# A change to a kernel

A Trainium2 kernel in Tile. Each change is traced through the code before it is run; then its result is given, and at the end why.

## The inputs

From the reference program:

~~~python
D_MODEL = 1024
BATCH = 1
SEQ = 256
DEPTH = 1
HEAD_DIM = 64
DSA_GROUPS = ((128, 1), (512, 4), (2048, 16))
DSA_HEADS_PER_GROUP = 4
DSA_HEADS = DSA_HEADS_PER_GROUP * len(DSA_GROUPS)
MOBA_HEADS = 8
MOBA_BLOCK = 256
MOBA_TOPK = 3
MOBA_Q_CHUNK = 64
D_FF = ((8 * D_MODEL // 3 + 127) // 128) * 128
DSA_WIDTH = DSA_HEADS * HEAD_DIM
MOBA_WIDTH = MOBA_HEADS * HEAD_DIM
DSA_OUT = DSA_HEADS_PER_GROUP * HEAD_DIM
IN_WIDTH = 3 * DSA_WIDTH + 3 * MOBA_WIDTH + 2 * D_MODEL
EPS = 1e-6
NEG = -1e30
f32 = jnp.float32
MLA_HEADS = 8
MLA_NOPE_DIM = 64
MLA_ROPE_DIM = 32
MLA_QK_DIM = MLA_NOPE_DIM + MLA_ROPE_DIM
MLA_V_DIM = 64
MLA_WIDTH = MLA_HEADS * MLA_V_DIM
MLA_Q_RANK = 384
MLA_KV_RANK = 256
ROPE_THETA = 10000.0
Q_BLOCK = 128
GLA_HEADS = 4
GLA_DV = D_MODEL // 2
GLA_DK = GLA_DV // 2
GLA_HEAD_K = GLA_DK // GLA_HEADS
GLA_HEAD_V = GLA_DV // GLA_HEADS
GLA_GATE_RANK = 16
GLA_GATE_TAU = 16.0
GLA_CHUNK = 64
D_FF_2 = -(-8 * D_MODEL // (3 * 256)) * 256
def setup_inputs(seed=0):
    out = dict(first_inputs(seed))
    for name, value in second_inputs(seed + 1).items():
        if name != "x":
            out[name + "_2"] = value
    return out
def setup_inputs(seed=0):
    import zlib
    import numpy as np
    out = dict(_drawn_inputs(seed))
    spreads = {}
    factors = {'norm_ffn1': 4.603,
     'norm_mix': 5.305,
     'norm_ffn2': 5.871,
     'ln_mix_2': 3.692,
     'mla_norm_cq_2': 8.0,
     'mla_norm_ckv_2': 8.0,
     'gla_b_gate_2': 4.179,
     'gla_norm_2': 8.0,
     'ln_ffn_2': 12.385,
     'final_norm_2': 8.064}
    for name, (base, spread) in spreads.items():
        noise = np.random.default_rng([zlib.crc32(name.encode()), seed]).standard_normal(out[name].shape)
        drawn = base * np.exp(spread * noise) if base else spread * noise
        out[name] = __import__('jax').numpy.asarray(drawn.astype(out[name].dtype))
    for name, factor in factors.items():
        out[name] = (out[name] * factor).astype(out[name].dtype)
    return out
~~~

## The kernel

This version passes the check below. Parts that the changes do not touch are left out, as marked.

~~~python
import math
from contextlib import ExitStack
import numpy as np
import concourse.bass as bass
import concourse.tile as tile
from concourse import mybir
from concourse._compat import with_exitstack
import concourse._compat as _compat
def _warn_once_fixed(msg, *args, **kwargs):
    kwargs.pop("level", None)
_compat.warn_once_per_call_stack = _warn_once_fixed
_compat.log.warn_once_per_call_stack = _warn_once_fixed
# ... lines 13 to 21 left out
OP = mybir.AluOpType
AX = mybir.AxisListType
P = 128
S = 256
D = 1024
DFF = 2816
BIG = 1e30
EPS = 1e-6
RAW_BUFS = 4
HL_BUFS = 10
HL_LAG = 2
SLOTS = 34
# ... lines 34 to 48 stand in the diff
         "b": (6.283203125, -1.7814338207244873e-05, -3.4824552130885422e-09)}
INV_FREQ = (1.0, 0.5623413324356079, 0.3162277638912201, 0.17782793939113617, 0.10000000149011612,
            0.05623412877321243, 0.03162277862429619, 0.017782794311642647, 0.009999999776482582,
            0.005623413249850273, 0.003162277862429619, 0.0017782794311642647,
            0.0010000000474974513, 0.000562341301701963, 0.0003162277862429619,
            0.00017782794020604342)
class WeightStream:
    def __init__(self, nc, raw_pool, hl_pool):
        self.nc, self.raw_pool, self.hl_pool = nc, raw_pool, hl_pool
        self.raws, self.subs, self.index = [], [], {}
        self.raw_tile, self.split_tile = {}, {}
        self.ndma = self.nsplit = self.ndone = 0
        self.hold = False
    def add(self, key, w, k0, nk, c0, ncol, kbase=0, raw=2048):
        per = 1
        while per * 2 * ncol <= 1024:
            per *= 2
        chunk = max(per, raw // (per * ncol) * per)
        for r0 in range(0, nk, chunk):
            rn = min(chunk, nk - r0)
            self.raws.append((w, k0 + r0, rn, c0, ncol))
            for s0 in range(r0, r0 + rn, per):
                n = min(per, r0 + rn - s0)
                for k in range(n):
                    self.index[key, kbase + s0 + k] = (len(self.subs), k)
                self.subs.append((len(self.raws) - 1, s0 - r0, n, s0 + n == r0 + rn))
    def pump(self, upto=None):
        while True:
# ... lines 77 to 87 left out
    def _dma(self, i):
        w, k0, nk, c0, ncol = self.raws[i]
        t = self.raw_pool.tile([P, nk, ncol], F32, name=f"wr{i}", tag="wr", bufs=RAW_BUFS)
        src = w[k0 * P:(k0 + nk) * P, c0:c0 + ncol].rearrange("(a p) c -> p a c", p=P)
        self.nc.sync.dma_start(t, src)
        self.raw_tile[i] = t
    def _split(self, i):
# ... lines 95 to 99 left out
        self.nc.scalar.activation(hi, raw, AF.Copy)
        self.nc.vector.tensor_tensor(lo, raw, hi.bitcast(F32), op=OP.subtract)
        self.split_tile[i] = (hi, lo)
        if last:
            del self.raw_tile[r]
# ... lines 105 to 108 left out
    def free(self, key, k):
        i, j = self.index[key, k]
        if j == self.subs[i][2] - 1:
            assert i == self.ndone, (key, k, i, self.ndone)
            del self.split_tile[i]
# ... lines 114 to 122 left out
def tile_hybrid_mla_gla(ctx: ExitStack, tc: tile.TileContext, a, out, stop=None):
    nc = tc.nc
    consts = ctx.enter_context(tc.tile_pool(name="consts", bufs=1))
# ... lines 126 to 135 left out
    def slot(shape, dt=F32):
        return slots.tile(shape, dt, name=nm("s"), tag="s", bufs=SLOTS)
    def tiny(n, dt=F32):
        return small.tile([P, n], dt, name=nm("t"), tag="t", bufs=24, padded_shape=[P, 16])
    def bank(tag):
        return psum.tile([P, 512], F32, name=nm("p"), tag=tag,
                         bufs={"gu": 3, "acc": 5}[tag])
    def mm3(acc, xh, xl, wh, wl, start, stop):
        nc.tensor.matmul(acc, xh, wh, start=start, stop=False)
        nc.tensor.matmul(acc, xh, wl, start=False, stop=False)
        nc.tensor.matmul(acc, xl, wh, start=False, stop=stop)
    ws = WeightStream(nc, raw_pool, hl_pool)
    w = {k: (v[0] if len(v.shape) == 3 else v) for k, v in a.items()}
    FFC = [(c, min(512, DFF - c)) for c in range(0, DFF, 512)]
    def plan_ffn(g, u, d, first=False):
        nchunk = len(FFC)
        def down(c):
            c0, wd = FFC[c]
            ws.add(d, w[d], c0 // P, wd // P, 0, D, c0 // P)
        for c, (c0, wd) in enumerate(FFC):
            for m in (g, u):
                if first and c == 0 and m == g:
                    for k, n in ((0, 2), (2, 2), (4, 4)):
                        ws.add((m, c), w[m], k, n, c0, wd, k)
                else:
                    ws.add((m, c), w[m], 0, 8, c0, wd)
# ... lines 162 to 164 left out
    def plan_a(name, c0, wd):
        ws.add((name, c0), w[name], 0, w[name].shape[0] // P, c0, wd)
    def plan_rows(name):
        ws.add(name, w[name], 0, w[name].shape[0] // P, 0, w[name].shape[1])
    def plan_halves(*names):
        for name in names:
            for n in range(2):
                ws.add((name, n), w[name], 0, w[name].shape[0] // P, n * 512, 512)
    plan_ffn("ffn1_gate", "ffn1_up", "ffn1_down", True)
    QA, KA, VA, QB, KB, VB, GA = 0, 768, 1536, 2304, 2816, 3328, 3840
    for c0, wd in ((VA, 512), (VB, 512), (VA + 512, 256),
                   (QB, 512), (KB, 512), (QA, 512), (QA + 512, 256), (KA, 512), (KA + 512, 256),
                   (GA, 512), (GA + 512, 512), (GA + 1024, 512), (GA + 1536, 512)):
        plan_a("w_in", c0, wd)
# ... lines 179 to 182 left out
    for c0, wd in ((CQ, 384), (GV, 512), (GLR, 272), (GLR + 272, 256), (GQK, 512),
                   (CKV, 288)):
        plan_a("w_in_2", c0, wd)
# ... lines 186 to 188 left out
    for c0, wd in ((GA2, 512), (GA2 + 512, 512), (GA2 + 1024, 512), (GA2 + 1536, 512)):
        plan_a("w_in_2", c0, wd)
    plan_halves("gla_w_o_2", "mla_w_o_2")
    plan_rows("w_out_2")
    plan_ffn("ffn_w_gate_2", "ffn_w_up_2", "ffn_w_down_2")
    x = [consts.tile([P, D], F32, name=f"x{t}") for t in range(2)]
    GROWS = [("norm_ffn1", 8), ("norm_mix", 8), ("norm_ffn2", 8), ("norm_final", 8), ("ln_mix_2", 8),
             ("ln_ffn_2", 8), ("mla_norm_cq_2", 3), ("mla_norm_ckv_2", 2), ("gla_norm_2", 1),
             ("gla_b_gate_2", 2)]
    grow = consts.tile([P, P], F32, name="grow")
    nc.scalar.preload_act_table_set("silu_and_others")
    dist_i = consts.tile([P, P], I32, name="dist_i")
    nc.gpsimd.iota(dist_i, pattern=[[-1, P]], base=0, channel_multiplier=1)
    ident = consts.tile([P, P], F32, name="ident")
# ... lines 203 to 208 stand in the diff
            a[name].rearrange("(r c) -> r c", c=P)
        (nc.scalar if r == 0 else nc.gpsimd).dma_start(grow[r:r + n, :], src)
        goff[name] = r
        r += n
    NG = r
    for n in range(2):
        nc.sync.dma_start(x[0][:, n * 512:(n + 1) * 512], a["x"][0, 0:P, n * 512:(n + 1) * 512])
    ws.pump(0)
    posi = consts.tile([P, 2], I32, name="posi")
    nc.gpsimd.dma_start(posi, a["positions_2"].rearrange("o (t p) -> p (o t)", p=P))
    wg2 = consts.tile([16, S], F32, name="wg2")
    nc.gpsimd.dma_start(wg2, w["gla_w_gate2_2"])
    gain0 = consts.tile([P, 8], F32, name="gain0")
    gains = consts.tile([P, NG], F32, name="gains")
    def load_gains(dst, n):
        p = bank("acc")
        nc.tensor.transpose(p[:, 0:n], grow[0:n, :], ident[0:n, 0:n])
        nc.vector.tensor_copy(dst, p[:, 0:n])
    def rstd_of(ss, n, width=1):
        ms, r = tiny(width), tiny(width)
        nc.gpsimd.tensor_scalar(ms, ss, 1.0 / n, EPS, op0=OP.mult, op1=OP.add)
        nc.gpsimd.tensor_tensor(r, ms, mhalf[:, 0:width], op=OP.pow)
        return r
    def norm_stat(xt, n):
        junk = [slot([P, 512]) for _ in range((n + 511) // 512)]
        ss = tiny(2)
        if n <= 512:
            nc.scalar.activation(junk[0][:, :n], xt, AF.Square, accum_out=ss[:, 0:1])
            return rstd_of(ss[:, 0:1], n)
        for h in range(2):
            nc.scalar.activation(junk[h], xt[:, h * 512:(h + 1) * 512], AF.Square,
                                 accum_out=ss[:, h:h + 1])
        tot = tiny(1)
        nc.gpsimd.tensor_tensor(tot, ss[:, 0:1], ss[:, 1:2], op=OP.add)
        return rstd_of(tot, n)
    class FT:
        def __init__(self, nk):
            self.hi = [slot([P, 2, S], F32R) for _ in range((nk + 1) // 2)]
            self.lo = [slot([P, 2, S], F32R) for _ in range((nk + 1) // 2)]
        def h(self, k, t=None):
            v = self.hi[k // 2][:, k % 2, :]
            return v if t is None else v[:, t * P:(t + 1) * P]
        def l(self, k, t=None):
            v = self.lo[k // 2][:, k % 2, :]
            return v if t is None else v[:, t * P:(t + 1) * P]
    def put(parts, pump=None):
        srcs = []
        for ft, k0, n, t, p, gain in parts:
            src = p[:, :n * P].rearrange("p (a c) -> p a c", c=P)
            if gain is not None:
                g = slot([P, n, P])
                nc.vector.tensor_tensor(g, src, gain.unsqueeze(2).to_broadcast([P, n, P]), op=OP.mult)
                src = g
            srcs.append(src)
        for i, ((ft, k0, n, t, p, gain), src) in enumerate(zip(parts, srcs)):
            prs = [(src[:, j:min(n, j + 2), :], ft.hi[(k0 + j) // 2], ft.lo[(k0 + j) // 2], min(2, n - j))
                   for j in range(0, n, 2)]
            for s_, h_, l_, m in prs:
                nc.scalar.activation(h_[:, 0:m, t * P:(t + 1) * P], s_[:, 0:m, :], AF.Copy)
            for s_, h_, l_, m in prs:
                nc.vector.tensor_tensor(l_[:, 0:m, t * P:(t + 1) * P], s_[:, 0:m, :],
                                        h_[:, 0:m, t * P:(t + 1) * P].bitcast(F32), op=OP.subtract)
            if pump:
                ws.pump(pump[i])
    def xpose(ft, t, src, gain, tag, pump=None):
        parts = []
        for half in range(2):
            p = bank(tag)
            for j in range(4):
                c = (half * 4 + j) * P
                nc.tensor.transpose(p[:, j * P:(j + 1) * P], src[:, c:c + P], ident)
            parts.append((ft, half * 4, 4, t, p, gain[:, half * 4:half * 4 + 4]))
        put(parts, pump)
    def ffn(g, u, d, xT, rstd, pend, finish, startup=False, mid=None):
# ... lines 283 to 285 left out
        def evac_g(c, t, p):
            s_ = slot([P, 512])
            nc.scalar.activation(s_[:, :FFC[c][1]], p[:, :FFC[c][1]], AF.Silu, scale=rstd[t])
            h[c, t] = s_
        def evac_u(c, t, p):
            s_ = h[c, t]
            wd = FFC[c][1]
            nc.vector.scalar_tensor_tensor(s_[:, :wd], p[:, :wd], rstd[t], s_[:, :wd],
                                           op0=OP.mult, op1=OP.mult)
        def part(m, c, t, p, ks):
            wd = FFC[c][1]
            for k in ks:
                wh, wl = ws.get((m, c), k)
                mm3(p[:, :wd], xT.h(k, t), xT.l(k, t), wh, wl, k == 0, k == 7)
        def trans(c, t):
            if c not in hT:
                hT[c] = FT(FFC[c][1] // P)
            p = bank("acc")
            n = FFC[c][1] // P
            for j in range(n):
                nc.tensor.transpose(p[:, j * P:(j + 1) * P], h[c, t][:, j * P:(j + 1) * P], ident)
            put([(hT[c], 0, n, t, p, None)])
            del h[c, t]
        acc = [[None, None], [None, None]]
        def down(c, t, k, ns=(0, 1)):
            wh, wl = ws.get(d, k)
            kk = k - FFC[c][0] // P
            for n in ns:
                if acc[t][n] is None:
                    acc[t][n] = bank("acc")
                cs = slice(n * 512, (n + 1) * 512)
# ... lines 317 to 321 left out
        if startup:
            for m in (g, u):
                ps_ = [bank("gu"), bank("gu")]
                for k0 in range(0, 8, 2):
                    for t in range(2):
# ... lines 327 to 329 left out
                        if k0 == 6:
                            (evac_g if m == g else evac_u)(0, t, ps_[t])
                    free(m, 0, range(k0, k0 + 2))
        else:
            for t in range(2):
                for m in (g, u):
                    p = bank("gu")
# ... lines 337 to 343 left out
        for c in range(1, nch):
# ... lines 345 to 347 left out
            for m in (g, u):
                ps_ = [bank("gu"), bank("gu")]
                for k0 in range(0, 8, nk):
                    ks = range(k0, k0 + nk)
                    for t in range(2):
                        part(m, c, t, ps_[t], ks)
                        if k0 + nk == 8:
                            (evac_g if m == g else evac_u)(c, t, ps_[t])
                    free(m, c, ks)
                    if nk == 2 and m == g and k0 in (2, 6):
                        trans(c - 1, k0 // 4)
                if nk == 4:
                    trans(c - 1, 0 if m == g else 1)
# ... lines 361 to 366 left out
        ka = list(range(FFC[c - 1][0] // P, FFC[c][0] // P))
        kb = list(range(FFC[c][0] // P, DFF // P))
        for i, k in enumerate(ka):
            down(c - 1, 0, k)
            if i in (0, 2):
                trans(c, i // 2)
        for k in kb:
            down(c, 0, k)
        nx = finish(0, acc[0], (0, 1))
        for n in range(2):
            for i, k in enumerate(ka + kb):
                cc = c - 1 if i < len(ka) else c
                if n and i == len(ka):
# ... lines 380 to 390 left out
    def run_all(gen):
        for _ in gen:
            pass
    def weave(main, side, period):
        at, due = 0, period
        for n in main:
            at += n
            while at >= due:
                due += period * (next(side, None) or 1)
    def gemm_a(name, c0, wd, xT, evac):
        ps_ = [bank("gu"), bank("gu")]
        for k0 in range(0, 8, 2):
            for t in range(2):
                for k in (k0, k0 + 1):
                    wh, wl = ws.get((name, c0), k)
                    mm3(ps_[t][:, :wd], xT.h(k, t), xT.l(k, t), wh, wl, k == 0, k == 7)
                if t:
                    ws.free((name, c0), k0)
                    ws.free((name, c0), k0 + 1)
                if k0 == 6:
                    evac(t, ps_[t])
                yield 6 * wd
    def gemm_b(name, c0, wd, xT, evac):
        for i in range(wd // P):
            if i % 2 == 0:
                p = bank("gu")
            ap = p[:, (i % 2) * S:(i % 2 + 1) * S]
            cs = slice(i * P, (i + 1) * P)
            for k in range(8):
                wh, wl = ws.get((name, c0), k)
# ... lines 421 to 423 left out
                if i == wd // P - 1:
                    ws.free((name, c0), k)
                if k == 7 and i % 2:
                    evac(i // 2, p)
                if k % 4 == 3:
                    yield 12 * S
    def rows_bcast(rstd):
        r = slot([P, S])
        b = [slot([P, P]) for _ in range(2)]
        for t in range(2):
            nc.gpsimd.tensor_copy(b[t], rstd[t].to_broadcast([P, P]))
        def go():
            p = bank("acc")
            for t in range(2):
                nc.tensor.transpose(p[:, t * P:(t + 1) * P], b[t], ident)
# ... lines 439 to 488 stand in the diff
        nc.gpsimd.iota(di[:, P:384], pattern=[[-1, S]], base=P, channel_multiplier=1)
        df = slot([P, 384])
        nc.vector.tensor_copy(df, di)
        mask = consts.tile([P, 384], F32, name="d_mask")
        nc.vector.tensor_scalar(mask, df, 0.0, BIG, op0=OP.is_lt, op1=OP.mult)
        causal = consts.tile([P, 384], F32, name="d_causal")
        nc.vector.tensor_tensor(causal, df, mask, op=OP.add)
        res = []
        for gi, (window, dil) in enumerate(((128, 1), (512, 4), (2048, 16))):
            d = consts.tile([P, 384], F32, name=f"d_g{gi}")
            inv = slot([P, 384])
            if dil == 1:
                nc.vector.tensor_scalar(inv, df, float(window), BIG, op0=OP.is_gt, op1=OP.mult)
            else:
                m = slot([P, 384], I32)
                nc.vector.tensor_scalar(m, di, dil - 1, None, op0=OP.bitwise_and)
                nc.vector.tensor_scalar(inv, m, 0.0, BIG, op0=OP.is_gt, op1=OP.mult)
# ... lines 506 to 518 stand in the diff
            nc.tensor.transpose(p[:, j * P:(j + 1) * P], src[:, j * P:(j + 1) * P], ident)
        put([(ft, k0, n, t, p, gain)])
    st = {"xT": None, "rstd": [None, None]}
    def gain_of(name):
        return gains[:, goff[name]:goff[name] + 8]
    def new_xT(t):
        if t == 0:
            st["xT"], st["rstd"] = FT(8), [None, None]
    half_sums = {}
    def half_stat(t, ns):
        if t not in half_sums:
            half_sums[t] = tiny(2)
        ss = half_sums[t]
        for n in ns:
            nc.scalar.activation(slot([P, 512]), x[t][:, n * 512:(n + 1) * 512], AF.Square,
                                 accum_out=ss[:, n:n + 1])
        if 1 in ns:
            del half_sums[t]
            tot = tiny(1)
            nc.gpsimd.tensor_tensor(tot, ss[:, 0:1], ss[:, 1:2], op=OP.add)
            return rstd_of(tot, D)
    def resid(t, acc, scale, ns):
        for n in ns:
            xs = x[t][:, n * 512:(n + 1) * 512]
            if scale == 1.0:
                nc.vector.tensor_tensor(xs, acc[n], xs, op=OP.add)
            else:
                nc.vector.scalar_tensor_tensor(xs, acc[n], scale, xs, op0=OP.mult, op1=OP.add)
# ... lines 547 to 549 left out
    def gemm_first(chunks, xT, pend):
        for t in range(2):
            for i, (name, c0, wd, evac) in enumerate(chunks):
                p = bank("gu")
                for k in range(8):
                    if t == 0 and i == 1 and k == 4:
                        pend()
                    wh, wl = ws.get((name, c0), k)
                    mm3(p[:, :wd], xT.h(k, t), xT.l(k, t), wh, wl, k == 0, k == 7)
                    if t == 1:
                        ws.free((name, c0), k)
                evac(t, p)
    def scaled(dst, p, r):
        nc.scalar.activation(dst, p, AF.Copy, scale=r)
    def chain(*gens):
        for g in gens:
            yield from g
    class Gates:
        def __init__(self):
            self.g = [[[slot([P, 512]) for n in range(2)] for t in range(2)] for m in range(2)]
            self.raw, self.on = [], False
        def put(self, i, t, p, r):
            g_ = self.g[i // 2][t][i % 2]
            if self.on:
                nc.scalar.activation(g_, p, AF.Sigmoid, scale=r)
            else:
                scaled(g_, p, r)
                self.raw.append(g_)
        def turn(self):
            self.on = True
            for g_ in self.raw:
                nc.scalar.activation(g_, g_, AF.Sigmoid)
    def merge(gates, pairs, wout, nxt, side, period):
        mT = FT(8)
        g = gates.g
        def trans(t, n):
            trans_rows(mT, 4 * n, t, g[0][t][n], 4, "gu")
        def up(j, t, n):
            name, yT, nk, m = pairs[j]
            p = bank("gu")
            for k in range(nk):
                wh, wl = ws.get((name, n), k)
                mm3(p, yT.h(k, t), yT.l(k, t), wh, wl, k == 0, k == nk - 1)
                if t:
                    ws.free((name, n), k)
            nc.vector.tensor_tensor(g[m][t][n], p, g[m][t][n], op=OP.mult)
            if j:
                nc.vector.tensor_tensor(g[0][t][n], g[0][t][n], g[1][t][n], op=OP.add)
        def first():
            for n in range(2):
                for t in range(2):
                    up(0, t, n)
                    yield 3 * 512 * pairs[0][2]
        while not gates.on:
            next(side)
        weave(first(), side, period)
# ... lines 606 to 616 stand in the diff
            for k in range(8):
                wh, wl = ws.get(wout, k)
# ... lines 619 to 626 stand in the diff
                    ws.free(wout, k)
                    if k == 2 and nx:
                        nx()
            nx = nxt(t, acc)
        ws.resume()
        return nx
    def mixer1(xT, rstd, pend, nxt):
        va = [[slot([P, 512]), slot([P, 256])] for t in range(2)]
        vb = [slot([P, 512]) for t in range(2)]
        gemm_first((("w_in", VA, 512, lambda t, p: scaled(va[t][0], p, rstd[t])),
                    ("w_in", VB, 512, lambda t, p: scaled(vb[t], p, rstd[t]))), xT, pend)
        R, bc_go = rows_bcast(rstd)
        run_all(gemm_a("w_in", VA + 512, 256, xT, lambda t, p: scaled(va[t][1], p[:, :256], rstd[t])))
        bc_go()
        Rb = R.unsqueeze(1).to_broadcast([P, 2, S])
        def qk(n, scale):
            tiles = [slot([P, 2, S]) for _ in range(n)]
            def evac(i, p):
                src = p.rearrange("p (a c) -> p a c", c=S)
                if scale:
                    nc.vector.scalar_tensor_tensor(tiles[i], src, scale, Rb, op0=OP.mult, op1=OP.mult)
                else:
                    nc.vector.tensor_tensor(tiles[i], src, Rb, op=OP.mult)
            def get(h):
                return tiles[h // 4][(h % 2) * 64:(h % 2) * 64 + 64, (h // 2) % 2, :]
            return evac, get
        eq, qb = qk(2, -0.125)
        run_all(gemm_b("w_in", QB, 512, xT, eq))
        ek, kb = qk(2, None)
# ... lines 656 to 699 stand in the diff
            return lambda i, p: e(i + n, p)
        def main1():
            yield from gemm_b("w_in", QA, 512, xT, eqa)
# ... lines 703 to 709 stand in the diff
            for i in range(4):
                yield from gemm_a("w_in", GA + 512 * i, 512, xT, lambda t, p: gt.put(i, t, p, rstd[t]))
        weave(main2(), side, PER2)
        return merge(gt, (("w_up_b", ybT, 4, 1), ("w_up_a", yaT, 2, 0)), "w_out", nxt, side, PER4)
    def rope_tables():
        c = RANGE
        iv = consts.tile([P, 16], F32, name="iv")
        for i, v in enumerate(INV_FREQ):
            nc.vector.memset(iv[:, i:i + 1], v)
        pf = consts.tile([P, 2], F32, name="posf")
        nc.vector.tensor_copy(pf, posi)
        def new():
            return consts.tile([P, 32], F32, name=nm("rp"))
        V = nc.vector
        def rint(dst, src, scale):
            V.tensor_scalar(dst, src, scale, MAGIC, op0=OP.mult, op1=OP.add)
            V.tensor_scalar(dst, dst, -MAGIC, None, op0=OP.add)
        def minus(r, src, k):
            V.scalar_tensor_tensor(r, src, -k, r, op0=OP.mult, op1=OP.add)
        r, n1, na, nb, n2, q = (new() for _ in range(6))
        for t in range(2):
            V.tensor_scalar(r[:, t * 16:(t + 1) * 16], iv, pf[:, t:t + 1], None, op0=OP.mult)
        rint(n1, r, 1.0 / (8192 * math.pi))
        rint(na, n1, 1.0 / 512)
        V.tensor_scalar(na, na, 512.0, None, op0=OP.mult)
        V.tensor_tensor(nb, n1, na, op=OP.subtract)
        minus(r, na, c["a"][0])
        minus(r, nb, c["a"][0])
        V.scalar_tensor_tensor(q, n1, -c["a"][1], r, op0=OP.mult, op1=OP.add)
# ... lines 739 to 743 left out
        V.tensor_scalar(q, n1, c["a"][3], None, op0=OP.mult)
# ... lines 745 to 747 left out
        V.tensor_tensor(r, r, q, op=OP.subtract)
        V.tensor_scalar(q, r, PI_IN, 2 * math.pi, op0=OP.is_gt, op1=OP.mult)
        V.tensor_tensor(r, r, q, op=OP.subtract)
        V.tensor_scalar(q, r, -PI_IN, 2 * math.pi, op0=OP.is_lt, op1=OP.mult)
        V.tensor_tensor(r, r, q, op=OP.add)
        V.scalar_tensor_tensor(q, r, -1.0, r, op0=OP.mult, op1=OP.max)
        V.tensor_scalar(q, q, -1.0, math.pi / 2, op0=OP.mult, op1=OP.add)
        cc = consts.tile([P, 2, 32], F32, name="rope_c")
        sn = consts.tile([P, 2, 32], F32, name="rope_s")
        r3, q3 = (v.rearrange("p (t c) -> p t c", c=16) for v in (r, q))
        for h in range(2):
            nc.scalar.activation(cc[:, :, h * 16:(h + 1) * 16], q3, AF.Sin)
            nc.scalar.activation(sn[:, :, h * 16:(h + 1) * 16], r3, AF.Sin, scale=(-1.0, 1.0)[h])
        return cc, sn
    def rope(v, t, n):
        cc, sn = tables
        cb = cc[:, t, :].unsqueeze(1).to_broadcast([P, n, 32])
        u1, u2 = slot([P, n, 32]), slot([P, n, 32])
        G = nc.gpsimd
        G.tensor_tensor(u1, v, cb, op=OP.mult)
        for h in range(2):
            o_, i_ = slice(h * 16, h * 16 + 16), slice(16 - h * 16, 32 - h * 16)
            G.tensor_tensor(u2[:, :, o_], v[:, :, i_],
                            sn[:, t, o_].unsqueeze(1).to_broadcast([P, n, 16]), op=OP.mult)
        G.tensor_tensor(v, u1, u2, op=OP.add)
    def gla_consts():
# ... lines 774 to 779 left out
        xf, up = slot([P, P]), slot([P, P])
        nc.vector.tensor_copy(xf, xx)
        nc.vector.tensor_scalar(up, dist_i, 0.0, None, op0=OP.is_lt)
        nc.vector.tensor_tensor(xf, xf, up, op=OP.mult)
        masks = {}
        for b in (2, 4, 8, 16, 32, 64, 128):
            m = consts.tile([P, P], U8, name=f"lm{b}")
# ... lines 787 to 789 left out
        for b in (64, 128):
            k = consts.tile([P, S], F32, name=f"keep{b}")
# ... lines 792 to 795 left out
    def mixer2(xT, rstd, pend, nxt):
        cq = [slot([P, 384]) for _ in range(2)]
        ckv = [slot([P, 288]) for _ in range(2)]
        glr = [tiny(16) for _ in range(2)]
        og = [slot([P, 512]) for _ in range(2)]
        def ev_lr(t, p):
            scaled(glr[t], p[:, :16], rstd[t])
            nc.scalar.activation(og[t][:, 0:256], p[:, 16:272], AF.Silu, scale=rstd[t])
        def ev_og(t, p):
            nc.scalar.activation(og[t][:, 256:512], p[:, :256], AF.Silu, scale=rstd[t])
        gv = [slot([P, 512]) for _ in range(2)]
# ... lines 807 to 809 left out
        Rb = R.unsqueeze(1).to_broadcast([P, 2, S])
# ... lines 811 to 813 left out
        gqk = [slot([P, 2, S]) for _ in range(2)]
        def ev_qk(i, p):
            src = p.rearrange("p (a c) -> p a c", c=S)
            nc.vector.scalar_tensor_tensor(gqk[i], src, (0.125, 1.0)[i], Rb, op0=OP.mult, op1=OP.mult)
        qt = [[slot([P, 4, 96]) for _ in range(2)] for _ in range(2)]
        kt = [[slot([P, 4, 96]) for _ in range(2)] for _ in range(2)]
        vm = [slot([P, 8, 64]) for _ in range(2)]
        qT = [slot([P, 2, S]) for _ in range(4)]
        kT = [slot([P, 2, S]) for _ in range(4)]
        def small_gemm(key, yT, nk, cs, evac, last):
            for t in range(2):
                p = bank("gu")
# ... lines 826 to 832 left out
                yield 3 * nk * n
        def mla_proj():
            yield from gemm_b("w_in_2", GQK, 512, xT, ev_qk)
            ready.add("gqk")
            for t in range(2):
                rq[t] = norm_stat(cq[t], 384)
                trans_rows(cqT, 0, t, cq[t], 3, gain=gains[:, goff["mla_norm_cq_2"]:][:, 0:3])
            yield from gemm_a("w_in_2", CKV, 288, xT, lambda t, p: scaled(ckv[t], p[:, :288], rstd[t]))
            for t in range(2):
                rkv[t] = norm_stat(ckv[t][:, 0:256], 256)
                rope(ckv[t][:, 256:288].unsqueeze(1), t, 1)
            for c in range(2):
# ... lines 845 to 847 left out
                yield from small_gemm(("mla_w_uq_2", 384 * c), cqT, 3, slice(0, 384), ev_q, True)
                trans_rows(ckvT, 0, c, ckv[c], 2, gain=gains[:, goff["mla_norm_ckv_2"]:][:, 0:2])
            for c in range(2):
                def ev_kv(t, p):
# ... lines 852 to 854 left out
                    nc.gpsimd.tensor_copy(kt[t][c][:, :, 64:96],
                                          ckv[t][:, 256:288].unsqueeze(1).to_broadcast([P, 4, 32]))
                yield from small_gemm("mla_w_ukv_2", ckvT, 2, slice(c * 512, (c + 1) * 512), ev_kv, c == 1)
        def mla_heads():
            while "mla" not in ready:
                yield
            for c in range(2):
                for src, dst, sc in ((qt, qT, -(96.0 ** -0.5)), (kt, kT, None)):
                    for t in range(2):
                        p = bank("acc")
                        for h in range(4):
                            nc.tensor.transpose(p[0:96, h * P:(h + 1) * P], src[t][c][:, h, :], ident)
                        for h2 in range(2):
                            d_ = dst[2 * c + h2][0:96, :, t * P:(t + 1) * P]
                            s_ = p[0:96, h2 * 256:(h2 + 1) * 256].rearrange("p (a c) -> p a c", c=P)
                            if sc:
                                nc.vector.tensor_scalar(d_, s_, sc, None, op0=OP.mult)
                            else:
# ... lines 873 to 890 stand in the diff
            bc_go()
            yield
            gT = slot([16, S])
            p = bank("acc")
            for t in range(2):
                nc.tensor.transpose(p[0:16, t * P:(t + 1) * P], glr[t], ident)
            nc.vector.tensor_copy(gT, p[0:16, 0:S])
            while "og" not in ready:
                yield
            nc.scalar.preload_act_table_set("natural_log_exp_and_others")
            yield
            p = bank("acc")
            for ct in range(2):
                nc.tensor.matmul(p[:, ct * S:(ct + 1) * S], wg2[:, ct * P:(ct + 1) * P], gT,
                                 start=True, stop=True)
            ab, mn = slot([P, 2, S]), slot([P, 2, S])
            for ct in range(2):
                b = gains[:, goff["gla_b_gate_2"] + ct:goff["gla_b_gate_2"] + ct + 1]
                z = p[:, ct * S:(ct + 1) * S]
                nc.scalar.activation(ab[:, ct, :], z, AF.Abs, bias=b)
                nc.vector.tensor_scalar(mn[:, ct, :], z, b, 0.0, op0=OP.add, op1=OP.min)
            nc.scalar.activation(ab, ab, AF.Exp, scale=-1.0)
            nc.scalar.activation(ab, ab, AF.Ln, bias=1.0)
            nc.vector.tensor_tensor(mn, mn, ab, op=OP.subtract)
            bc = {}
            for b in (128, 64):
                bc[b] = slot([P, 2, S])
                for ct in range(2):
                    nc.vector.tensor_tensor_scan(bc[b][:, ct, :], keep[b], mn[:, ct, :], 0.0,
                                                 op0=OP.mult, op1=OP.add)
            yield Y1
            gq, gk = gqk
            A = [slot([P, 2, 2, P]) for _ in range(2)]
            A01 = [slot([P, 2, P]) for _ in range(2)]
            levels = [1, 2, 4, 8, 16, 32, 64, 128, 256]
            X, E = {1: (gk, gq)}, {}
            def blk(v, b):
                return v.rearrange("p a (n b) -> p (a n) b", b=b)
            def dist(b):
                hb, n = b // 2, 512 // b
                E[b] = slot([P, 2, S])
                s3 = blk(bc[128 if b >= 128 else 64], b)
                c = hb if b == S else b
                nc.vector.tensor_tensor(blk(E[b], b)[:, :, 0:c], s3[:, :, 0:c],
                                        s3[:, :, hb - 1:hb].to_broadcast([P, n, c]), op=OP.subtract)
            def decay(b):
                hb, e3 = b // 2, blk(E[b], b)
                src = blk(bc[128], b) if b == S else e3
                nc.scalar.activation(e3[:, :, hb:b], src[:, :, hb:b], AF.Exp, scale=1.0 / 16)
                nc.scalar.activation(e3[:, :, 0:hb], e3[:, :, 0:hb], AF.Exp, scale=-1.0 / 16)
            def decayed(b):
                hb, e3 = b // 2, blk(E.pop(b), b)
                x_ = slot([P, 2, S])
                x3 = blk(x_, b)
                nc.vector.tensor_tensor(x3[:, :, 0:hb], blk(gk, b)[:, :, 0:hb], e3[:, :, 0:hb], op=OP.mult)
                nc.vector.tensor_tensor(x3[:, :, hb:b], blk(gq, b)[:, :, hb:b], e3[:, :, hb:b], op=OP.mult)
                X[b] = (x_, x_)
            def level_mm(X, Y, r, tiles):
                p = bank("acc").rearrange("p (h t c) -> p h t c", t=2, c=P)
                rs = slice(r * 64, r * 64 + 64)
                for h in range(2):
                    for n, (jt, it) in enumerate(tiles):
                        nc.tensor.matmul(p[:, h, n, :], X[rs, h, jt * P:(jt + 1) * P],
# ... lines 954 to 957 left out
            def take_level(b, ps_):
                for r, p in enumerate(ps_):
                    if b == S:
                        nc.vector.tensor_copy(A01[r], p[:, :, 0, :])
                    elif b == 1:
                        nc.vector.tensor_tensor(flat(A[r]), flat(p),
                                                ident.unsqueeze(1).to_broadcast([P, 4, P]), op=OP.mult)
                    else:
                        nc.vector.copy_predicated(flat(A[r]),
                                                  lmask[b].unsqueeze(1).to_broadcast([P, 4, P]), flat(p))
            n, ps_ = len(levels), {}
            for i in range(-2, n + 1):
                while i == 0 and "gqk" not in ready:
                    yield
                if 0 <= i < n:
                    b = levels[i]
                    tiles = ((0, 1),) if b == S else ((0, 0), (1, 1))
                    ps_[i] = [level_mm(*X[b], r, tiles) for r in range(2)]
                    del X[b]
# ... lines 977 to 980 left out
                if i >= 1:
                    take_level(levels[i - 1], ps_.pop(i - 1))
                if 1 <= i + 3 < n:
                    dist(levels[i + 3])
                yield YG if i < n else Y2
            o = [bank("acc"), bank("acc")]
            for h in range(4):
                c = slice(h * P, (h + 1) * P)
# ... lines 989 to 992 left out
            ys = []
            for t in range(2):
                ss = tiny(4)
                junk = slot([P, 512])
                for h in range(4):
                    c = slice(h * P, (h + 1) * P)
# ... lines 999 to 1022 left out
        gt = Gates()
# ... lines 1024 to 1039 left out
        def f(t, acc, ns=(0, 1)):
# ... lines 1041 to 1068 left out
    d_mask, d_causal, d_dsa = dist
# ... lines 1070 to 1136 left out
~~~

## The check

Each version is built for the chip and then run in the instruction-level simulator with its race detector on. The run must end, and the outputs must be finite and agree with the reference within bounds. A version can fail by a data race, a semaphore race, a deadlock, NaN or inf, wrong values, a read of memory that it has not written, or a refusal by the build. The simulator fills memory that was never written with NaN and refuses most reads of bytes that still belong to an earlier tile. Tile gives a tile its slot at its first write; tiles of one tag take their slots in the order in which the code first writes them, while other ready work may be reordered; a deadlock over slots is found when the kernel is built. The race detector takes semaphore waits and drains, with what follows from them, as order. Queue order serves between TensorE's matmuls and transposes, except in the row-tile case below; on another engine it does not order a compute instruction's write after an earlier compute instruction's read, whatever the distance. It also counts as data races, when nothing orders them, two engines on one PSUM bank and 32-partition quadrant, reads included; two matmuls from different row tiles of one tiling mode into one bank and quadrant; and two Pool instructions in which different Q7 cores both read or both write the same 16 partitions, the cores being counted from each operand's start partition. A wait on an engine's compute instruction covers its earlier compute instructions. Most reads of SBUF or PSUM bytes last written under another tensor's name are refused, padding included.

## Change 1, to the kernel above

~~~diff
--- before.py
+++ after.py
@@ -34,15 +34,20 @@
 PER1 = 4600
 PER2 = 4600
 PER3 = 4300
+LAG1 = 2
+LAG2 = 4
+LAG3 = 2
+KA1 = 0
+KA2 = 1
 PER4 = 4600
-PER5 = 4600
-Y1 = 4
+PER5 = 5000
+Y1 = 1
 Y2 = 1
-Y3 = 4
+Y3 = 5
 Y4 = 2
 Y5 = 2
 Y6 = 2
-YG = 1.2
+YG = 1.3
 MAGIC = 12582912.0
 PI_IN = 3.1415925
 RANGE = {"a": (25736.0, -0.072967529296875, -1.4264136552810669e-05, 1.0195435606874526e-09),
@@ -203,6 +208,8 @@
     nc.vector.tensor_scalar(ident, dist_i, 0.0, None, op0=OP.is_equal)
     mhalf = consts.tile([P, 8], F32, name="mhalf")
     nc.vector.memset(mhalf, -0.5)
+    mone = consts.tile([P, 4], F32, name="mone")
+    nc.vector.memset(mone, -1.0)
     goff, r = {}, 0
     for name, n in GROWS:
         src = a[name].rearrange("o (r c) -> (o r) c", c=P) if len(a[name].shape) == 2 else \
@@ -439,50 +446,97 @@
             nc.scalar.activation(r, p[:, 0:S], AF.Copy)
         return r, go
     SPAN = ((0, P), (P, 3 * P))
-    def attention(heads, qT, kT, v, y, lsum, bias_of, group, lag):
-        n = len(heads)
-        sc, pt, mn = {}, {}, {}
-        for step in range(n + lag + 1):
-            i = step
-            if i < n:
-                h = heads[i]
-                b = bias_of(h)
-                p = bank("acc")
-                q, k = qT(h), kT(h)
-                nc.tensor.matmul(p[:, 0:P], q[:, 0:P], k[:, 0:P], start=True, stop=True)
-                nc.tensor.matmul(p[:, P:3 * P], q[:, P:S], k, start=True, stop=True)
-            i = step - 1
-            if 0 <= i < n and i % group == group - 1:
-                for j in range(i - group + 1, i + 1):
+    def attention(pairs, qT, kT, v, out, bias_of, group, lag, after_exp=None):
+        n = len(pairs)
+        sc, pt, mn, y = {}, {}, {}, [None]
+        def scores(i):
+            p = [bank("acc"), bank("acc")]
+            for t, (b0, b1) in enumerate(SPAN):
+                for a_, h in enumerate(pairs[i]):
+                    nc.tensor.matmul(p[a_][:, b0:b1], qT(h)[:, t * P:(t + 1) * P], kT(h)[:, 0:b1 - b0],
+                                     start=True, stop=True)
+            return p
+        def minima(i, ps_):
+            b = [bias_of(h) for h in pairs[i]]
+            sc[i], m = [slot([P, 384]) for _ in range(2)], tiny(4)
+            for t, (b0, b1) in enumerate(SPAN):
+                for a_ in range(2):
+                    c = slice(2 * a_ + t, 2 * a_ + t + 1)
+                    init = 3e38 if i % group == 0 else mn[i // group][:, c]
+                    nc.vector.tensor_tensor_reduce(sc[i][a_][:, b0:b1], ps_[a_][:, b0:b1], b[a_][:, b0:b1],
+                                                   1.0, init, OP.add, OP.min, m[:, c])
+            mn[i // group] = m
+        def softmax(g):
+            l, m = tiny(4 * group), mn.pop(g)
+            for j in range(group):
+                for a_ in range(2):
                     for t, (b0, b1) in enumerate(SPAN):
-                        nc.scalar.activation(sc[j][:, b0:b1], sc[j][:, b0:b1], AF.Exp,
-                                             bias=mn[i // group][t], scale=-1.0, accum_out=lsum(t, j))
-            i = step
-            if i < n:
-                s_ = slot([P, 384])
-                sc[i] = s_
-                m = [tiny(1), tiny(1)]
-                for t, (b0, b1) in enumerate(SPAN):
-                    init = 3e38 if i % group == 0 else mn[i // group][t]
-                    nc.vector.tensor_tensor_reduce(s_[:, b0:b1], p[:, b0:b1], b[:, b0:b1], 1.0, init,
-                                                   OP.add, OP.min, m[t])
-                mn[i // group] = m
-            i = step - lag
-            if 0 <= i < n:
+                        c = 2 * a_ + t
+                        s_ = sc[g * group + j][a_][:, b0:b1]
+                        nc.scalar.activation(s_, s_, AF.Exp, bias=m[:, c:c + 1], scale=-1.0,
+                                             accum_out=l[:, 4 * j + c:4 * j + c + 1])
+            for j in range(1, group):
+                nc.gpsimd.tensor_tensor(l[:, 0:4], l[:, 0:4], l[:, 4 * j:4 * j + 4], op=OP.add)
+            r = tiny(4)
+            nc.gpsimd.tensor_tensor(r, l[:, 0:4], mone, op=OP.pow)
+            for j in range(group):
+                for a_ in range(2):
+                    for t, (b0, b1) in enumerate(SPAN):
+                        c = 2 * a_ + t
+                        s_ = sc[g * group + j][a_][:, b0:b1]
+                        nc.gpsimd.tensor_scalar(s_, s_, r[:, c:c + 1], None, op0=OP.mult)
+        def turned(i):
+            pt[i] = []
+            for a_ in range(2):
                 p = bank("acc")
                 for j in range(3):
-                    nc.tensor.transpose(p[:, j * P:(j + 1) * P], sc[i][:, j * P:(j + 1) * P], ident)
-                pt[i] = slot([P, 384])
-                nc.scalar.activation(pt[i], p[:, 0:384], AF.Copy)
-                del sc[i]
-            i = step - lag - 1
+                    nc.tensor.transpose(p[:, j * P:(j + 1) * P], sc[i][a_][:, j * P:(j + 1) * P], ident)
+                e = slot([P, 384])
+                nc.scalar.activation(e, p[:, 0:384], AF.Copy)
+                pt[i].append(e)
+            del sc[i]
+        def values(g):
+            if g % 2 == 0:
+                y[0] = bank("acc")
+            c0 = g % 2 * S
+            for i in range(g * group, (g + 1) * group):
+                st, sp = i == g * group, i == (g + 1) * group - 1
+                for t in range(2):
+                    for a_, h in enumerate(pairs[i]):
+                        nc.tensor.matmul(y[0][a_ * 64:a_ * 64 + 64, c0 + t * P:c0 + S], v(h, t),
+                                         pt[i][a_][:, t * S:S + t * P], start=st and t == 0,
+                                         stop=sp and t == 1)
+                del pt[i]
+            ys = y[0][:, c0:c0 + S]
+            nc.scalar.activation(out.h(g), ys, AF.Copy)
+            nc.vector.tensor_tensor(out.l(g), ys, out.h(g).bitcast(F32), op=OP.subtract)
+            if g % 2:
+                y[0] = None
+        for step in range(n + lag + 1):
+            i, some = step - 1, False
+            ps_ = None
+            if step < n:
+                ps_, some = scores(step), True
+            if 0 <= i < n and i % group == group - 1:
+                softmax(i // group)
+                some = True
+                if i == n - 1 and after_exp:
+                    after_exp()
+            if step < n:
+                minima(step, ps_)
+            del ps_
+            if some:
+                yield
+            i, some = step - lag, False
             if 0 <= i < n:
-                h, e = heads[i], pt.pop(i)
-                st, sp = i % group == 0, i % group == group - 1
-                nc.tensor.matmul(y(0, h), e[:, 0:P], v(h, 0), start=st, stop=sp)
-                nc.tensor.matmul(y(1, h), e[:, P:2 * P], v(h, 0), start=st, stop=False)
-                nc.tensor.matmul(y(1, h), e[:, 2 * P:384], v(h, 1), start=False, stop=sp)
-            yield
+                turned(i)
+                some = True
+            i -= 1
+            if 0 <= i < n and i % group == group - 1:
+                values(i // group)
+                some = True
+            if some:
+                yield
     def build_dist():
         di = slot([P, 384], I32)
         nc.gpsimd.iota(di[:, 0:P], pattern=[[-1, P]], base=0, channel_multiplier=1)
@@ -506,13 +560,6 @@
             nc.vector.tensor_tensor(d, causal, inv, op=OP.add)
             res.append(d)
         return mask, causal, res
-    def norm_y(y, lsum, nh, wd):
-        rl = tiny(nh)
-        nc.vector.reciprocal(rl, lsum)
-        o = slot([P, nh, wd])
-        nc.vector.tensor_tensor(o, y.rearrange("p (h d) -> p h d", d=wd),
-                                rl.unsqueeze(2).to_broadcast([P, nh, wd]), op=OP.mult)
-        return o.rearrange("p h d -> p (h d)")
     def trans_rows(ft, k0, t, src, n, tag="acc", gain=None):
         p = bank(tag)
         for j in range(n):
@@ -606,11 +653,10 @@
         run_all(side)
         up(1, 0, 0)
         up(1, 1, 0)
+        up(1, 0, 1)
         trans(0, 0)
-        up(1, 0, 1)
+        up(1, 1, 1)
         trans(1, 0)
-        up(1, 1, 1)
-        trans(0, 1)
         nx = None
         for t in range(2):
             acc = [bank("acc"), bank("acc")]
@@ -619,8 +665,8 @@
                 for n in range(2):
                     cs = slice(n * 512, (n + 1) * 512)
                     mm3(acc[n], mT.h(k, t), mT.l(k, t), wh[:, cs], wl[:, cs], k == 0, k == 7)
-                if t == 0 and k == 2:
-                    trans(1, 1)
+                if t == 0 and k in (KA1, KA2):
+                    trans(int(k == KA2), 1)
                 if t == 1:
                     if k == 4:
                         ws.pause()
@@ -656,44 +702,24 @@
         run_all(gemm_b("w_in", KB, 512, xT, ek))
         ybT, yaT = FT(4), FT(2)
         def moba():
-            y = [bank("acc"), bank("acc")]
-            ls = [tiny(8), tiny(8)]
             def bias_of(h):
                 b = slot([P, 384])
                 nc.gpsimd.tensor_scalar(b, d_causal, float(np.float32(2.0) ** np.float32(-(h + 1.0))),
                                         None, op0=OP.mult)
                 return b
-            yield from attention(list(range(8)), qb, kb, lambda h, t: vb[t][:, h * 64:h * 64 + 64],
-                                 lambda t, h: y[t][:, h * 64:h * 64 + 64],
-                                 lambda t, i: ls[t][:, i:i + 1], bias_of, 1, 2)
-            o = [norm_y(y[t], ls[t], 8, 64) for t in range(2)]
-            yield Y4
-            for t in range(2):
-                trans_rows(ybT, 0, t, o[t], 4)
-                yield
+            yield from attention([(h, h + 1) for h in range(0, 8, 2)], qb, kb,
+                                 lambda h, t: vb[t][:, h * 64:h * 64 + 64], ybT, bias_of, 1, LAG1)
         def dsa():
-            y = [bank("acc"), bank("acc")]
-            ls = [tiny(12), tiny(12)]
             def bias_of(h):
                 b = slot([P, 384])
                 sl = float(np.float32(2.0) ** np.float32(-8.0 * (h + 1.0) / 12))
                 nc.gpsimd.tensor_scalar(b, d_dsa[h // 4], sl, None, op0=OP.mult)
                 return b
-            order = [j + 4 * g for j in range(4) for g in range(3)]
-            yield from attention(order, qa, ka,
+            while "qka" not in ready:
+                yield
+            yield from attention([(j + 4 * g, j + 4 * g + 1) for j in (0, 2) for g in range(3)], qa, ka,
                                  lambda h, t: va[t][h // 8][:, (h % 8) * 64:(h % 8) * 64 + 64],
-                                 lambda t, h: y[t][:, (h % 4) * 64:(h % 4) * 64 + 64],
-                                 lambda t, i: ls[t][:, i:i + 1], bias_of, 3, 4)
-            gt.turn()
-            o = []
-            for t in range(2):
-                l4 = tiny(4)
-                nc.vector.tensor_reduce(l4, ls[t].rearrange("p (a b) -> p a b", b=3), axis=AX.X, op=OP.add)
-                o.append(norm_y(y[t][:, 0:256], l4, 4, 64))
-            yield Y6
-            for t in range(2):
-                trans_rows(yaT, 0, t, o[t], 2)
-                yield
+                                 yaT, bias_of, 3, LAG2, gt.turn)
         eqa, qa = qk(3, -0.125)
         eka, ka = qk(3, None)
         def off(e, n):
@@ -703,7 +729,8 @@
             yield from gemm_b("w_in", QA + 512, 256, xT, off(eqa, 2))
             yield from gemm_b("w_in", KA, 512, xT, eka)
             yield from gemm_b("w_in", KA + 512, 256, xT, off(eka, 2))
-        gt = Gates()
+            ready.add("qka")
+        gt, ready = Gates(), set()
         side = chain(moba(), dsa())
         weave(main1(), side, PER1)
         def main2():
@@ -873,18 +900,9 @@
                                 nc.scalar.activation(d_, s_, AF.Copy)
                         yield
         def mla():
-            y = [bank("acc"), bank("acc")]
-            ls = [tiny(8), tiny(8)]
-            yield from attention(list(range(8)), lambda h: qT[h // 2][0:96, h % 2, :],
+            yield from attention([(h, h + 1) for h in range(0, 8, 2)], lambda h: qT[h // 2][0:96, h % 2, :],
                                  lambda h: kT[h // 2][0:96, h % 2, :], lambda h, t: vm[t][:, h, :],
-                                 lambda t, h: y[t][:, h * 64:h * 64 + 64],
-                                 lambda t, i: ls[t][:, i:i + 1], lambda h: d_mask, 1, 2)
-            gt.turn()
-            o = [norm_y(y[t], ls[t], 8, 64) for t in range(2)]
-            yield Y5
-            for t in range(2):
-                trans_rows(yaT, 0, t, o[t], 4)
-                yield
+                                 yaT, lambda h: d_mask, 1, LAG3, gt.turn)
         ready = set()
         yaT, ybT = FT(4), FT(4)
         def gla():
~~~

### Trace

1. The diff, hunk by hunk.
 - Constants: LAG1=2, LAG2=4, LAG3=2, KA1=0, KA2=1 are new. PER5, Y1, Y3 and YG change, which alters only the interleaving.
 - `mone`, [P,4] in `consts`, is set to -1.0 by VectorE.
 - `attention` handles pairs of heads: two "acc" banks of scores, `tiny(4)` minima, softmax normalised before the transposes, values written as y transposed into one "acc" bank, evacuated straight to `out.h(g)`/`out.l(g)`.
 - `norm_y` is removed.
 - `merge`: the order of `up`/`trans` changes, with `trans(0,1)` and `trans(1,1)` moved into the k loop.
 - `moba`, `dsa` and `mla` become calls to the new form; `dsa` waits for "qka"; `ready` is new in `mixer1`.

2. Scores. For pair (0,1), `get(h)` takes partitions 0-63 for h=0 and 64-127 for h=1, so these are two row tiles. Do they share a bank? `p[a_]` gives a_=0 one bank and a_=1 another, and every pair is (even, odd), so one bank sees one row tile. Later reuse of a bank follows its readers. In MLA both operands start at partition 0 with 96 rows. For t=0 the columns are 0:128 with keys 0:128; for t=1 they are 128:384 with keys 0:256, as before. The second `start=True` clears bits, not data, and nothing accumulates here.

3. Minima. `m[:, c]` with c=2a_+t fills columns 0..3. With group 3, pair 1 starts from pair 0's column c, and the pairs (0,1),(4,5),(8,9) keep h%4 equal to a_. So the running minimum is per output head, as the joint softmax needs. At i=3 the initial value is 3e38 again.

4. Softmax. `l` is `tiny(12)`, inside the padded 16. ScalarE writes columns 4j+c, twelve in all; Pool adds 4:8 and 8:12 into 0:4, then raises to `mone`. Every column is written first. The attained minimum contributes exp(0)=1, so the sum is at least 1 and no zero is inverted. `pow` on Pool with a tensor exponent is the form `rstd_of` already runs. All Pool operands are SBUF and start at partition 0, so core k stays on its own 16 partitions; Tile adds the waits for the in-place chain. `mone` is fully written as [P,4].

5. Step order. With lag 2, `softmax(i)` is at step i+1, `turned(i)` at i+2, `values(i)` at i+3. With group 3 and lag 4, `softmax(0)` is at step 3 and `turned(0)` at step 4; `softmax(1)` is at step 6, `turned(3)` at step 7, `values(0)` at 7, `values(1)` at 10. The last step is n+lag=10, so nothing is dropped. Moba ends at step 6 with `values(3)`.

6. Values. `e` columns 0:256 hold keys 0-127 against queries 0-255, and columns 256:384 hold keys 128-255 against queries 128-255. The slice `t*S:S+t*P` gives 0:256 and 256:384; the outputs are c0:c0+256 and c0+128:c0+256. Shapes match: v is [128,64], output is 64 partitions.
 Does `start` of one head destroy the other? The Trainium skill's PSUM page says the clear covers the bank across only the quadrants written. Heads a_=0 and 1 write quadrants 0-1 and 2-3, so the interleaved groups stay apart. In group 3 only i=first, t=0 starts; the other five per head accumulate onto set bits.
 For g=1, the start clears the bits of g=0's columns, whose sum is finished; data stays. The matmul with the stop flag writes only the later 128 columns, but that page says the flag has no observable effect on hardware.

7. Bank conflicts on `y[0]`. ScalarE reads `ys` for `out.h(g)`, then VectorE reads `ys` and `out.h(g)`, so the second read waits for the first. TensorE's next half writes the same bank; Tile serialises same-bank pairs of two engines. The two column tiles use the full row extent, so they are not different row tiles.

8. Layout. Moba and MLA write chunk g with heads 2g, 2g+1 on partitions 0-63 and 64-127, which is feature order 128g onward in FT(4). DSA gives chunk 0 outputs 0,1 and chunk 1 outputs 2,3, in FT(2). This equals the old transposed rows. Both tiles of FT are written before `merge` reads.

9. Acc banks, 5. Could an even `y` bank held to the odd group close a cycle? It leaves four; scores take two and are freed by minima, each transpose bank is freed by its copy. GLA's level banks are freed by readers that need no later bank. No cycle shows.

10. Slots, 34, in main1/moba. At step 3: xT 8, va 4, vb 2, R 1, qb/kb 2 (tile 0 of each is last read by scores(1)), qa about 2, making 19; sc of two pairs 4, pt 2, bias 2, new sc 2 give 29. It fits.

11. Slots in main2/dsa. The ticks at 4600 put step 4 near 24576, with 2 gates written. Live: xT 8, va 4, qa/ka 4 (tile 0 of each is last read by scores(3)), ybT 4, gates 2 = 22; sc of pairs 0-3 makes 30; two biases 32; sc[4] makes 34. Is this a cycle? `turned(0)` transposes need only sc[0], normalised at step 3, and acc banks after the two of scores(4); three remain. They are ready work that may go ahead, freeing two slots. So it is not a cycle.
 Step 5: scores(5) needs no slot and frees the last of qa/ka, so 18 + sc 8 + pt 2 + bias 2 + sc 2 = 32. Steps 6-7: sc and pt together stay at 12, gates reach 4, giving 32, and the e tiles bring 34 while their sc are released by transposes. `values(0)` then frees six.

12. Slots in MLA. qT[i] and kT[i] hold exactly one pair, so they are freed pair by pair, offsetting the doubled sc. The composition of mixer2's side is left out; the total cannot be formed.

13. `ready` in mixer1 is assigned before `main1`, `moba` or `dsa` runs; `main1` adds "qka" when exhausted, before main2. No dsa read precedes ka. `gt.turn` fires at step 6, so `while not gates.on: next(side)` ends. Later gates go through Sigmoid directly.

14. Merge. `trans(0,1)` at k=0 follows `up(1,0,1)` and precedes the k=4 read; `trans(1,1)` at k=1 follows `up(1,1,1)` and precedes t=1. Weights are still freed in order: (name,0) before (name,1). These transposes use "gu", not the held acc banks. Printed code has no remaining `norm_y` call.

15. Weighing. No certain fault was found. The riskiest access is the shared `y[0]` bank with two interleaved groups, closed by the `a_ * 64` partition split. The remaining risk is slot pressure in main2, where the count reaches 34 of 34, and in the unprinted part of mixer2. The forecast is a pass.

Verdict before the run: it passes the check (chance of passing: 77 in 100).

### Result

The version passed the check.

## Why change 1 passed

A near version read memory that it had not written, or went out of bounds:

~~~text
RuntimeError: Attempt to read data for sbuf tensor s174_2170 (id: 369) accessed memory that's potentially conflicting with
  - s235_2513 (line 142, id: 427)
~~~

From that version to this one:

~~~diff
--- before.py
+++ after.py
@@ -716,4 +716,6 @@
                 nc.gpsimd.tensor_scalar(b, d_dsa[h // 4], sl, None, op0=OP.mult)
                 return b
+            while "qka" not in ready:
+                yield
             yield from attention([(j + 4 * g, j + 4 * g + 1) for j in (0, 2) for g in range(3)], qa, ka,
                                  lambda h, t: va[t][h // 8][:, (h % 8) * 64:(h % 8) * 64 + 64],
@@ -728,5 +730,6 @@
             yield from gemm_b("w_in", KA, 512, xT, eka)
             yield from gemm_b("w_in", KA + 512, 256, xT, off(eka, 2))
-        gt = Gates()
+            ready.add("qka")
+        gt, ready = Gates(), set()
         side = chain(moba(), dsa())
         weave(main1(), side, PER1)
~~~

The place most likely to break is the start of `dsa`. The shortened `moba` yields 10 times. `main1` totals 24576+12288+24576+12288 = 73728, so `PER1 = 4600` gives 16 ticks. Without a gate the 11th tick, due at 50600 and taken at 52224, enters `dsa`. The heads 0,1 scores find `ka` tile 0, evacuated just before 49152. The 12th tick, taken at 55296, issues scores of heads 4,5, which read `ka` tile 1. Its evacuation is only traced just before 61440. Tile can order a read only after writes already traced, so that read has no writer.

`while "qka" not in ready:` makes those ticks empty. `ready.add("qka")` runs after the last `gemm_b`, so every `eqa` and `eka` write is traced before any `dsa` score, and Tile adds the waits.

The near version differs only by those lines, and its message refuses a read of `s174_2170` because the bytes conflict with `s235_2513`. Likely `s174` is a `qa`/`ka` tile read early and `s235` another tile of tag `s` in the same slot; the message names no role. The deciding rule, that bytes still belonging to another tile may not be read, comes from the check and the message; the trace order comes from the code.

On a chip. No chip run of this version is shown, and a pass in the simulator leaves that open.

The trace in hindsight. Step 13 decided it: `"qka"` is added when `main1` is exhausted, and "No dsa read precedes ka". It gave the closing line but did not count the 10 yields against 16 ticks, which shows the gate is needed. One step is false in a detail that does not touch the verdict: step 1 says that `trans(1,1)` was moved into the k loop, but it already stood there at `k == 2` and only moved to `k == KA2`; only `trans(0,1)` was moved in. Recounted, steps 10 and 11 fit: 29 slots, then 22 live, 30, 32 and 34 against `SLOTS = 34`, with `turned(0)`'s transposes needing no slot. Step 12 rested on left-out lines of `mixer2`, and step 9's bank argument on "No cycle shows"; the pass settles both slot and bank doubts for the build.

To carry over. When a change shortens one generator in a chain woven beside a producer, count its yields against the producer's ticks, and check that a readiness gate puts every producer write before the next generator's first read in code order.
